# A change to a kernel

A Trainium2 kernel in Tile. Each change is traced through the code before it is run; then its result is given, and at the end why.

## The inputs

From the reference program:

~~~python
D_MODEL = 2048
BATCH = 1
SEQ = 1024
DEPTH = 1
D_MIX = D_MODEL
D_GMLP = D_MIX // 2
D_LRU = D_MIX - D_GMLP
CHUNK = 128
GMLP_HEAD_DIM = 128
N_GMLP_HEADS = D_GMLP // GMLP_HEAD_DIM
LRU_BLOCK = 128
N_LRU_BLOCKS = D_LRU // LRU_BLOCK
CONV_WIDTH = 4
LRU_C = 8.0
D_PLE = 256
EPS = 1e-6
D_IN_PROJ = 3 * D_GMLP + 2 * D_LRU
kernel_name = "hymba_gmlp_rglru_sandwich_ple"
_first_inputs = setup_inputs
_narrow_inputs = setup_inputs
~~~

The reference program's inputs, by name, type and shape:

~~~text
x: float32 [1, 1024, 2048]
p: float32 [1, 1, 1024, 256]
pre_g: float32 [1, 2048]
w_in: float32 [1, 2048, 5120]
gmlp_ln_g: float32 [1, 1024]
gmlp_ln_b: float32 [1, 1024]
gmlp_ws: float32 [1, 8, 128, 128]
gmlp_bs: float32 [1, 8, 128]
conv_w: float32 [1, 4, 1, 1024]
conv_b: float32 [1, 1024]
w_a: float32 [1, 8, 128, 128]
b_a: float32 [1, 8, 128]
w_x: float32 [1, 8, 128, 128]
b_x: float32 [1, 8, 128]
lam: float32 [1, 1024]
gmlp_out_g: float32 [1, 1024]
lru_out_g: float32 [1, 1024]
w_out: float32 [1, 2048, 2048]
post_g: float32 [1, 2048]
w_pe: float32 [1, 256, 2048]
w_pg: float32 [1, 2048, 2048]
~~~

## The kernel

This version passes the check below.

~~~python
from contextlib import ExitStack
import concourse.bass as bass
import concourse.tile as tile
from concourse import mybir
from concourse.masks import make_identity
from concourse._compat import with_exitstack
F32 = mybir.dt.float32
F32R = mybir.dt.float32r
AF = mybir.ActivationFunctionType
ALU = mybir.AluOpType
P = 128
T = 1024
D = 2048
TH = 512
NH = 8
NC = 4
EPS = 1e-6
N_RAW = 5
N_HL = 3
N_ACT = 32
N_LD = 4
N_H = 8
_COLS = [("pre_g", 16), ("ln_g", 8), ("ln_b", 8), ("conv_w", 32), ("conv_b", 8), ("b_a", 8),
         ("b_x", 8), ("lam", 8), ("gmlp_out_g", 8), ("lru_out_g", 8), ("post_g", 16)]
_OFF = {}
_n = 0
for _name, _w in _COLS:
    _OFF[_name] = _n
    _n += _w
NCOL = _n
TWOS = (2, 2, 2, 2)
ONES = (1,) * 8
SET1 = (2, 2, 2, 1, 1)
W_AHEAD = 2
A_AHEAD = 3
@with_exitstack
def block_kernel(ctx: ExitStack, tc: tile.TileContext, xq, pT, w_v, w_l1, w_l2, w_u1, w_u2, w_o4, w_o1, w_o2, w_g4, w_g1,
                 w_g2, w_e, wsT, w_ax, cols, bs, outq):
    nc = tc.nc
    cpool = ctx.enter_context(tc.tile_pool(name="const", bufs=1))
    pool = ctx.enter_context(tc.tile_pool(name="work", bufs=1))
    zp = ctx.enter_context(tc.tile_pool(name="zp", bufs=8, space=bass.MemoryType.PSUM))
    dpool = ctx.enter_context(tc.tile_pool(name="spill", bufs=1, space=bass.MemoryType.DRAM))
    HALF = [slice(0, TH), slice(TH, T)]
    load, store = nc.sync, nc.scalar
    def dram(name, *shape):
        return dpool.tile(list(shape), F32, name=name)
    def quarters(name):
        return [[dram(f"{name}{q}_{c}", P, 2, TH) for c in range(NC)] for q in range(4)]
    xn_d, y_d, yn_d, o_d, h_d = (quarters(n) for n in ("xn", "y", "yn", "o", "h"))
    m_d = [[dram(f"m{h}_{j}", P, TH) for j in range(2)] for h in range(NH)]
    def parts(name, n, names):
        return [{k: dram(f"{name}{u}_{k}", P, TH) for k in names} for u in range(n)]
    cv = cpool.tile([P, NCOL], F32, name="cv")
    ones_r = cpool.tile([P, P], F32R, name="ones_r")
    ones = ones_r.bitcast(F32)
    ident = cpool.tile([P, P], F32, name="ident")
    def col(name, i):
        o = _OFF[name] + i
        return cv[:, o:o + 1]
    def t_raw():
        return pool.tile([P, T], F32, tag="raw", bufs=N_RAW, name="w_raw")
    def t_act(name, dtype=F32, shape=(P, 2, TH)):
        return pool.tile(list(shape), dtype, tag="act", bufs=N_ACT, name=name)
    def t_ld(name, shape=(P, 2, TH), dtype=F32):
        return pool.tile(list(shape), dtype, tag="ld", bufs=N_LD, name=name)
    def t_h(name):
        return pool.tile([P, TH], F32, tag="h", bufs=N_H, name=name)
    def psum(name="z"):
        return zp.tile([P, TH], F32, tag="z", name=name)
    def sub(out, a, b, engine=None):
        (engine or nc.vector).tensor_tensor(out=out, in0=a, in1=b, op=ALU.subtract)
    def add(out, a, b, engine=None):
        (engine or nc.vector).tensor_tensor(out=out, in0=a, in1=b, op=ALU.add)
    def mul(out, a, b, engine=None):
        (engine or nc.vector).tensor_tensor(out=out, in0=a, in1=b, op=ALU.mult)
    def copy(out, src):
        nc.scalar.activation(out=out, in_=src, func=AF.Copy)
    def split(hi, lo, src):
        copy(hi, src)
        sub(lo, src, hi.bitcast(F32))
    def rsqrt_small(dst, src, n):
        s = cpool.tile([P, n], F32, tag=f"rs_s{n}", bufs=2, name="rs_s")
        nc.scalar.activation(out=s, in_=src, func=AF.Sqrt)
        nc.vector.reciprocal(out=dst, in_=s)
        mul(s, dst, dst)
        mul(s, s, src)
        nc.vector.tensor_scalar(out=s, in0=s, scalar1=-0.5, scalar2=1.5, op0=ALU.mult, op1=ALU.add)
        mul(dst, dst, s)
    def rms_small(accs, n, dst):
        m = dst.shape[1]
        ps = psum("g")
        for j in range(m):
            for i, acc in enumerate(accs):
                nc.tensor.matmul(ps[:, j:j + 1], lhsT=acc[:, j * P:(j + 1) * P], rhs=ones[:, 0:1],
                                 start=i == 0, stop=i == len(accs) - 1)
        v = cpool.tile([P, m], F32, tag=f"rms_v{m}", bufs=2, name="rms_v")
        nc.vector.tensor_scalar(out=v, in0=ps[:, 0:m], scalar1=1.0 / n, scalar2=EPS,
                                op0=ALU.mult, op1=ALU.add)
        rsqrt_small(dst, v, m)
    def spread(src, dst):
        hi = cpool.tile([P, 4], F32R, tag="sp_hi", bufs=2, name="sp_hi")
        lo = cpool.tile([P, 4], F32R, tag="sp_lo", bufs=2, name="sp_lo")
        split(hi, lo, src)
        dgs = []
        for r in (hi, lo):
            dgs.append(pool.tile([P, 4, P], F32R, tag="h", bufs=N_H, name="diag"))
            nc.vector.tensor_tensor(out=dgs[-1], in0=ident.unsqueeze(1).broadcast_to([P, 4, P]),
                                    in1=r.bitcast(F32).unsqueeze(2).broadcast_to([P, 4, P]), op=ALU.mult)
        yield 1
        ps = psum("g")
        for i, dg in enumerate(dgs):
            nc.tensor.matmul(ps, lhsT=ones_r, rhs=dg.rearrange("p a b -> p (a b)"),
                             start=i == 0, stop=i == 1)
        copy(dst, ps)
    def add_sq(acc, src, first, tmp=None):
        if first:
            nc.scalar.activation(out=acc, in_=src, func=AF.Square)
        else:
            tmp = t_h("sq") if tmp is None else tmp
            nc.scalar.activation(out=tmp, in_=src, func=AF.Square)
            add(acc, acc, tmp)
    smalls = {}
    def norm(accs, n, s, j, wait):
        yield wait
        for acc in accs[1:]:
            add(accs[0], accs[0], acc)
        hi, lo = (pool.tile([P, TH], F32R, tag="h", bufs=N_H, name="sq" + k) for k in "hl")
        split(hi, lo, accs[0])
        yield 1
        ps, v, r, dst = psum("g"), t_h("var"), t_h("std"), pool.tile([P, TH], F32, tag="s", bufs=4, name="s")
        for i, a in enumerate((hi, lo)):
            nc.tensor.matmul(ps, lhsT=ones_r, rhs=a, start=i == 0, stop=i == 1)
        nc.vector.tensor_scalar(out=v, in0=ps, scalar1=1.0 / n, scalar2=EPS, op0=ALU.mult, op1=ALU.add)
        nc.scalar.activation(out=r, in_=v, func=AF.Sqrt)
        if j:
            yield 1
        nc.vector.reciprocal(out=dst, in_=r)
        mul(r, dst, dst)
        mul(r, r, v)
        nc.vector.tensor_scalar(out=r, in0=r, scalar1=-0.5, scalar2=1.5, op0=ALU.mult, op1=ALU.add)
        mul(dst, dst, r)
        s[j] = dst
    def norm_x(accs, n, s, j, wait):
        yield wait
        small = cpool.tile([P, 4], F32, tag="small", bufs=4, name="small")
        smalls[j] = small
        rms_small(accs, n, small)
        yield 1
        dst = pool.tile([P, TH], F32, tag="s", bufs=4, name="s")
        yield from spread(small, dst)
        s[j] = dst
    marks, steps, tasks, early = [], [], [], {}
    def load_late(out, src):
        ins = load.dma_start(out=out, in_=src)
        if marks:
            tc.add_manual_dep(ins.ins, marks[-1].ins.name,
                              mybir.DependencyInfo(mybir.DependencyClass.Sync, mybir.DependencyReason.DATA),
                              reason="load_late")
    def spawn(task):
        wait(task, [0, task])
    def wait(task, entry):
        n = next(task, None)
        if n is not None:
            entry[0] = n
            tasks.append(entry)
    def tick():
        for entry in tasks[:]:
            entry[0] -= 1
            if entry[0] <= 0 and entry in tasks:
                tasks.remove(entry)
                wait(entry[1], entry)
    def has(d, j):
        while j not in d:
            assert tasks, j
            print("forced", j, len(marks))
            tick()
        return d[j]
    class Step:
        def __init__(self, load, prep, mm, post=None, acts=()):
            self.load, self.prep, self.mm, self.post, self.acts = load, prep, mm, post, list(acts)
            self.raws, self.hl, self.lead = None, None, A_AHEAD
            steps.append(self)
    def prepare(m):
        for f in steps[m].acts:
            f()
        steps[m].acts = ()
    def issue():
        n = 0
        while n < len(steps):
            for m in range(n, min(n + W_AHEAD + 2, len(steps))):
                if steps[m].raws is None:
                    steps[m].raws = steps[m].load()
                if steps[m].hl is None and m <= n + W_AHEAD:
                    steps[m].hl = steps[m].prep(*steps[m].raws)
                if n == 0:
                    prepare(m)
            tick()
            for m in range(n, min(n + A_AHEAD + 1, len(steps))):
                if m - n <= steps[m].lead:
                    prepare(m)
            for f in early.get(n, ()):
                f()
            steps[n].mm(steps[n].hl)
            steps[n].hl = None
            if steps[n].post is not None:
                steps[n].post()
            n += 1
        while tasks:
            tick()
    def weights(src, start=False):
        raw = t_raw()
        if start:
            for c in HALF:
                load.dma_start(out=raw[:, c], in_=src[:, c])
        else:
            load.dma_start(out=raw, in_=src)
        return raw
    def heads(raw, start=False):
        hl = pool.tile([P, 2, T], F32R, tag="hl", bufs=N_HL, name="w_hl")
        for c in HALF if start else (slice(0, T),):
            split(hl[:, 0, c], hl[:, 1, c], raw[:, c])
        return hl
    class Acts:
        def __init__(self, name, fetch, t_d=None, made_t=False):
            self.fetch, self.made, self.made_t = fetch, {}, made_t
            self.t1_d, self.t2_d = t_d or [[dram(f"{name}t{n}_{c}", P, 2, TH) for c in range(NC)] for n in (1, 2)]
        def put(self, v, c, src):
            a = t_act("a" + v + "h", F32R), t_act("a" + v + "l", F32R)
            split(a[0], a[1], src)
            self.made[v, c] = a
        def again(self, d, c):
            t = t_ld("t")
            load_late(t, d[c])
            return t
        def make(self, v, c):
            if (v, c) in self.made:
                return
            if v in ("11", "21"):
                self.put(v, c, self.fetch({"11": 0, "21": 2}[v], c))
            elif v in ("T1", "T2") and self.made_t:
                self.put(v, c, self.again(self.t2_d if v == "T2" else self.t1_d, c))
            elif v in ("T1", "T2"):
                x11, x12 = self.fetch(0, c), self.fetch(1, c)
                sub(x11, x12, x11)
                x22 = self.fetch(3, c)
                t2 = t_ld("t2")
                sub(t2, x22, x11)
                store.dma_start(out=self.t2_d[c], in_=t2)
                self.put("T2", c, t2)
                store.dma_start(out=self.t1_d[c], in_=x11)
                self.put("T1", c, x11)
            elif v in ("T3", "22"):
                x12, x22 = self.fetch(1, c), self.fetch(3, c)
                sub(x12, x22, x12)
                self.put("T3", c, x12)
                self.put("22", c, x22)
            else:
                x21, t2 = self.fetch(2, c), self.again(self.t2_d, c)
                sub(x21, x21, t2)
                self.put("T4", c, x21)
        def calls(self, v, cs):
            return [lambda v=v, c=c: self.make(v, c) for c in cs]
    class Acts3(Acts):
        def make(self, v, c):
            if (v, c) in self.made:
                return
            if v in ("T1", "T2"):
                x11, x12 = self.fetch(0, c), self.fetch(1, c)
                sub(x12, x12, x11)
                self.put("T1", c, x12)
                x22 = self.fetch(3, c)
                sub(x22, x22, x12)
                store.dma_start(out=self.t2_d[c], in_=x22)
                self.put("T2", c, x22)
            elif v == "T4":
                x21, t2 = self.fetch(2, c), self.again(self.t2_d, c)
                sub(x21, x21, t2)
                self.put("T4", c, x21)
            else:
                Acts.make(self, v, c)
    class Group:
        def __init__(self, w, n, acts):
            self.w, self.n, self.acts = w, n, acts
            self.raws, self.s_d = {}, None
        def step(self, get, v, j, qs, prep, fresh=True, post=None):
            m = 8 // self.n
            def mm(hl):
                pss = get()
                for i in range(m):
                    kp = j * m + i
                    a = [x[:, kp % 2] for x in self.acts.made[v, kp // 2]]
                    for n, (w, x) in enumerate(((0, 0), (1, 0), (0, 1))):
                        for u, ps in enumerate(pss):
                            o = (i * self.n + u) * P
                            ins = nc.tensor.matmul(ps, lhsT=hl[:, w, o:o + P], rhs=a[x],
                                                   start=fresh and kp == 0 and n == 0,
                                                   stop=kp == 7 and n == 2, skip_group_check=True)
                            if (i, n, u) == (0, 0, 0):
                                marks.append(ins)
            def loads():
                return [weights(self.s_d[j] if q == "s" else self.w[j, q]) for q in qs]
            return Step(loads, prep, mm, (lambda: [f() for f in post]) if post else None,
                        self.acts.calls(v, range(j * m // 2, (j * m + m + 1) // 2)))
        def bank(self):
            pss = []
            def get():
                if not pss:
                    pss.extend(psum() for _ in range(self.n))
                return pss
            return get
        def each(self, f, get, last):
            return [lambda u=u: f(u, get()[u]) for u in range(self.n)] if last else []
        def set1a(self, p1):
            tiles, end = range(self.n), self.n - 1
            self.pa = self.bank()
            for j in tiles:
                self.step(self.pa, "11", j, (0,), heads, True,
                          self.each(p1, self.pa, j == end))
        def set1b(self, p2):
            tiles, end = range(self.n), self.n - 1
            pb = self.bank()
            for j in tiles:
                self.step(pb, "21", j, (1,), heads, True, self.each(p2, pb, j == end))
        def set1c(self, u2):
            tiles, end = range(self.n), self.n - 1
            def prep(a21, a22, a11, j):
                add(a21, a21, a22)
                sub(a22, a21, a11)
                if self.s_d is None:
                    self.raws["s1", j] = a21
                else:
                    store.dma_start(out=self.s_d[j], in_=a21)
                return heads(a22)
            for j in tiles:
                self.step(self.pa, "T2", j, (2, 3, 0), lambda *a, j=j: prep(*a, j), False, self.each(u2, self.pa, j == end))
        def set1d(self, u4):
            tiles, end = range(self.n), self.n - 1
            for j in tiles:
                self.step(self.pa, "T1", j, ("s",) if self.s_d else (),
                          lambda *s1, j=j: heads(*s1 or (self.raws.pop(("s1", j)),)), False,
                          self.each(u4, self.pa, j == end))
        def alone_6(self, p6):
            pb, end = self.bank(), self.n - 1
            def prep(a21, a22, a11, j):
                add(a21, a21, a22)
                sub(a22, a21, a11)
                self.raws["s1", j] = a21
                return heads(a22)
            for j in range(self.n):
                self.step(pb, "T2", j, (2, 3, 0), lambda *a, j=j: prep(*a, j), True, self.each(p6, pb, j == end))
        def alone_5(self, p5):
            pb, end = self.bank(), self.n - 1
            for j in range(self.n):
                self.step(pb, "T1", j, (), lambda j=j: heads(self.raws.pop(("s1", j))), True,
                          self.each(p5, pb, j == end))
        def set2_7(self, p7):
            self.pa = self.bank()
            def prep(a11, a21):
                sub(a11, a11, a21)
                self.raws["s3"] = a11
                return heads(a11)
            self.step(self.pa, "T3", 0, (0, 2), prep, True, self.each(p7, self.pa, True))
        def s4(self, a12):
            add(a12, a12, self.raws.pop("s3"))
            return a12
        def set2_4(self, p74, late, hold=False):
            def prep(a22=None, a12=None):
                if late:
                    return heads(self.raws.pop("22"))
                hl = heads(a22)
                t = self.raws["s4"] = t_act("s4", shape=(P, T)) if hold else a12
                sub(t, a12, a22)
                if hold:
                    spawn(summed())
                return hl
            def summed():
                yield 1
                self.s4(self.raws["s4"])
            self.step(self.pa, "T4", 0, () if late else (3, 1), prep, False, self.each(p74, self.pa, True))
        def set2_3(self, p3, late, hold=False):
            pb = self.bank()
            def prep(a12=None, a22=None):
                if late:
                    self.raws["22"] = a22
                    sub(a12, a12, a22)
                else:
                    a12 = self.raws.pop("s4")
                return heads(a12 if hold else self.s4(a12))
            self.step(pb, "22", 0, (1, 3) if late else (), prep, True, self.each(p3, pb, True))
    def groups(w, sizes, acts):
        at = 0
        for n in sizes:
            yield at, Group(w[at:at + n], n, acts)
            at += n
    sums = [0]
    def sum_places(n):
        sums[0] += 1
        return [dram(f"s{sums[0]}_{j}", P, T) for j in range(n)]
    def set1(w, at, sizes, acts, make, lead=2, early_half=False):
        both = []
        for n in sizes:
            both.append((Group(w[at:at + n], n, acts), make(at, n)))
            at += n
        more = list(both)
        def one(k):
            for g, f in more[:1]:
                if k:
                    g.set1b(f.p2)
                    more.pop(0)
                else:
                    g.set1a(f.p1)
        for k in (0, 1) * lead:
            one(k)
        for g, f in both[:-2]:
            g.set1c(f.u2)
            one(0)
            g.set1d(f.u4)
            one(1)
        for g, f in both[-2:]:
            if early_half:
                g.s_d = sum_places(g.n)
            g.set1c(f.u2)
        for g, f in both[-2:]:
            g.set1d(f.u4)
    def ahead(at, calls):
        for i, f in enumerate(calls):
            early.setdefault(at[i * len(at) // len(calls)], []).append(f)
    class First1:
        def __init__(self, d, at, done):
            self.d, self.at, self.done, self.t = d, at, done, {}
        def p1(self, u, ps):
            self.t[u] = t_h("c11")
            copy(self.t[u], ps)
        def p2(self, u, ps):
            t = self.t[u]
            add(t, t, ps)
            self.done(self.at + u, t)
        def put(self, k, u, ps):
            t = t_h(k)
            copy(t, ps)
            store.dma_start(out=self.d[self.at + u][k], in_=t)
        def u2(self, u, ps):
            self.put("u2", u, ps)
        def u4(self, u, ps):
            self.put("u4", u, ps)
    class Units:
        def __init__(self, name, w4, w1, w2, acts, done, held=()):
            self.d = parts(name, NH, ("p1", "u2", "u4"))
            self.w4, self.w1, self.w2 = w4, w1, w2
            self.acts, self.done, self.held, self.t = acts, done, held, {}
        def set_a(self):
            for n in (0, 4):
                g = Group(self.w4[n:n + 4], 4, self.acts)
                g.set1b(lambda u, ps, n=n: self.p2(n + u, ps))
                g.set1a(lambda u, ps, n=n: self.p1(n + u, ps))
        def p2(self, u, ps):
            self.t[u] = t_h("c11")
            copy(self.t[u], ps)
        def p1(self, u, ps):
            p1, t = t_h("p1"), self.t.pop(u)
            copy(p1, ps)
            store.dma_start(out=self.d[u]["p1"], in_=p1)
            add(t, t, ps)
            self.done(u, 0, t)
        def set_b(self):
            for at, m in [(0, 2)] + [(u, 1) for u in range(2, NH)]:
                g = Group((self.w1 if m == 2 else self.w2)[at:at + m], m, self.acts)
                n = len(steps)
                g.alone_6(lambda u, ps, at=at: self.p6(at + u, ps))
                g.alone_5(lambda u, ps, at=at: self.p5(at + u, ps))
                steps[n].acts.extend(lambda u=u: self.load1(u) for u in range(at, at + m))
        def load1(self, u):
            self.t[u] = t_h("p1")
            load_late(self.t[u], self.d[u]["p1"])
        def p6(self, u, ps):
            t = self.t[u]
            add(t, t, ps)
            store.dma_start(out=self.d[u]["u2"], in_=t)
        def p5(self, u, ps):
            t = t_h("u4")
            add(t, self.t.pop(u), ps)
            store.dma_start(out=self.d[u]["u4"], in_=t)
        def set_c(self):
            gs = [Group(self.w2[u:u + 1], 1, self.acts) for u in range(NH)]
            hold = self.held
            free = [u for u in range(2, NH) if u not in hold]
            order = [(7, 0), (3, 0), (7, 1), (3, 1), (4, 0), (4, 1)]
            order += [(k, u) for u in free for k in (7, 3, 4)]
            for us in (hold[:2], hold[2:]):
                order += [(k, u) for k in (7, 4) for u in us]
            f = {7: lambda u: gs[u].set2_7(lambda _, ps: self.p7(u, ps)),
                 4: lambda u: gs[u].set2_4(lambda _, ps: self.p74(u, ps), u not in hold, u in hold),
                 3: lambda u: gs[u].set2_3(lambda _, ps: self.p3(u, ps), u not in hold, u in hold)}
            for k, u in order + [(3, u) for u in hold]:
                n = len(steps)
                f[k](u)
                if k == 7:
                    steps[n].acts.append(lambda u=u: self.load3(u))
                self.also(steps[n], k, u)
        def also(self, step, k, u):
            pass
        def load3(self, u):
            self.t[u] = t_act("u42")
            for i, k in enumerate(("u4", "u2")):
                load_late(self.t[u][:, i], self.d[u][k])
        def p7(self, u, ps):
            t = t_h("c22")
            add(t, self.t[u][:, 0], ps)
            self.done(u, 3, t)
        def p74(self, u, ps):
            t = self.t[u][:, 1]
            add(t, t, ps)
            self.done(u, 2, t)
        def p3(self, u, ps):
            t = self.t[u][:, 0]
            add(t, t, ps)
            self.done(u, 1, t)
    store.dma_start(out=cv, in_=cols)
    make_identity(nc, ident)
    nc.vector.tensor_scalar(out=ones_r, in0=ident, scalar1=0.0, scalar2=1.0, op0=ALU.mult, op1=ALU.add)
    cs = cpool.tile([P, 8], F32, name="cs")
    ncs = cpool.tile([P, 8], F32, name="ncs")
    def softplus8():
        lam = cv[:, _OFF["lam"]:_OFF["lam"] + 8]
        y, z, z2, q = (cpool.tile([P, 8], F32, name=f"lam_{n}") for n in ("y", "z", "z2", "q"))
        nc.scalar.activation(out=y, in_=lam, func=AF.Abs)
        nc.scalar.activation(out=y, in_=y, func=AF.Exp, scale=-1.0)
        nc.vector.tensor_scalar(out=z, in0=y, scalar1=2.0, scalar2=None, op0=ALU.add)
        nc.vector.reciprocal(out=z, in_=z)
        mul(z, z, y)
        mul(z2, z, z)
        nc.vector.memset(q, 1.0 / 19.0)
        for d in (17, 15, 13, 11, 9, 7, 5, 3, 1):
            mul(q, q, z2)
            nc.vector.tensor_scalar(out=q, in0=q, scalar1=1.0 / d, scalar2=None, op0=ALU.add)
        mul(q, q, z)
        nc.vector.tensor_scalar(out=z2, in0=lam, scalar1=-1.0, scalar2=0.0, op0=ALU.mult, op1=ALU.max)
        nc.vector.scalar_tensor_tensor(out=q, in0=q, scalar=2.0, in1=z2, op0=ALU.mult, op1=ALU.add)
        nc.vector.tensor_scalar(out=cs, in0=q, scalar1=8.0, scalar2=None, op0=ALU.mult)
        nc.vector.tensor_scalar(out=ncs, in0=q, scalar1=-8.0, scalar2=None, op0=ALU.mult)
    xr, rb = {}, {}
    accx = [t_act("accx") for _ in range(2)]
    order = [(i, c) for i in range(2) for c in range(NC)]
    def load_x(q, c):
        t = xr[q, c] = t_act("xr")
        if (q, c) == (0, 0):
            for e in range(2):
                load.dma_start(out=t[:, e], in_=xq[q, c][:, e])
        else:
            load.dma_start(out=t, in_=xq[q, c])
    def square_x(q, c):
        j = q % 2
        if (q, c) == (j, 0):
            nc.scalar.activation(out=accx[j], in_=xr[q, c], func=AF.Square)
        else:
            tmp = t_ld("xsq")
            nc.scalar.activation(out=tmp, in_=xr[q, c], func=AF.Square)
            add(accx[j], accx[j], tmp)
    v_d = [dram(f"v{tb}", P, 2, TH) for tb in range(8)]
    st = cpool.tile([P, 8, 2, 6], F32, name="st")
    xs = {}
    def split_x(q, c):
        a = t_act("xsh", F32R), t_act("xsl", F32R)
        i = q // 2
        for e in range(2):
            g = col("pre_g", 8 * i + 2 * c + e)
            nc.scalar.activation(out=a[0][:, e], in_=xr[q, c][:, e], func=AF.Copy, scale=g)
            nc.vector.scalar_tensor_tensor(out=a[1][:, e], in0=xr[q, c][:, e], scalar=g,
                                           in1=a[0][:, e].bitcast(F32), op0=ALU.mult, op1=ALU.subtract)
        xs[0] = a
    def v_pass(j, n):
        pss = []
        def mm(i, c, hl, a):
            if not pss:
                pss.extend(psum() for _ in range(4))
            for e in range(2):
                for m, (x, w) in enumerate(((0, 0), (0, 1), (1, 0))):
                    for b, ps in enumerate(pss):
                        ins = nc.tensor.matmul(ps, lhsT=a[x][:, e, b * P:(b + 1) * P],
                                               rhs=hl[:, w, e * TH:(e + 1) * TH],
                                               start=(i, c, e, m) == (0, 0, 0, 0),
                                               stop=(i, c, e, m) == (1, NC - 1, 1, 2))
                        if (e, m, b) == (0, 0, 0):
                            marks.append(ins)
        def out(b):
            has(rb, j)
            t = t_h("v")
            nc.scalar.activation(out=t, in_=pss[b], func=AF.Gelu_apprx_tanh, scale=smalls[j][:, b:b + 1])
            nc.vector.bn_stats(out=st[:, 4 * j + b, n], in_=t)
            store.dma_start(out=v_d[4 * j + b][:, n], in_=t)
        def finish():
            yield 4 if n == 0 else 1
            for b in range(4):
                out(b)
        for i, c in order:
            first = (j, n, i, c) == (0, 0, 0, 0)
            a = []
            def acts(i=i, c=c, a=a):
                if n == 0 and j == 0:
                    load_x(2 * i, c)
                split_x(2 * i + j, c)
                a.extend(xs.pop(0))
                if n == 0:
                    square_x(2 * i + j, c)
                elif j == 0:
                    load_x(2 * i + 1, c)
            def post(i=i, c=c):
                if (i, c) == order[-1]:
                    if n == 0:
                        spawn(norm_x([accx[j][:, 0], accx[j][:, 1]], D, rb, j, 1))
                    spawn(finish())
            Step(lambda i=i, c=c, first=first: [weights(w_v[c, 2 * n + i], first)],
                 lambda raw, first=first: heads(raw, first),
                 lambda hl, i=i, c=c, a=a: mm(i, c, hl, a), post, [acts])
        return steps[-len(order):]
    def fetch_x(q, c):
        t = t_ld("xn")
        if (q, c) not in xr:
            load_late(t, xn_d[q][c])
            return t
        x = xr.pop((q, c))
        for e in range(2):
            nc.vector.scalar_tensor_tensor(out=t[:, e], in0=x[:, e],
                                           scalar=col("pre_g", 8 * (q // 2) + 2 * c + e),
                                           in1=has(rb, q % 2), op0=ALU.mult, op1=ALU.mult)
        store.dma_start(out=xn_d[q][c], in_=t)
        return t
    ax1 = Acts("x", fetch_x)
    v_pass(0, 0)
    v_pass(0, 1)
    first = len(steps)
    v_pass(1, 0)
    v_pass(1, 1)
    steps[first].acts.append(softplus8)
    ahead(range(first + 2, first + 10), ax1.calls("11", range(NC)) + ax1.calls("21", range(NC)))
    first = len(steps)
    l_d = parts("l", NH, ("c11", "u2", "u4"))
    u_d = parts("u", NH, ("p7", "p74", "p3"))
    set1(w_l1, 0, SET1, ax1, lambda at, n: First1(
        l_d, at, lambda u, t: store.dma_start(out=l_d[u]["c11"], in_=t)))
    def mixing():
        ws = pool.tile([P, NH, P], F32, tag="acc", bufs=1, name="ws")
        load_late(ws, wsT)
        for h in range(NH):
            nc.gpsimd.affine_select(out=ws[:, h], in_=ws[:, h], compare_op=ALU.is_ge, fill=0.0,
                                    base=0, pattern=[[1, P]], channel_multiplier=-1)
        mb = t_ld("mb", (P, NH, P))
        load_late(mb, bs.broadcast_to([P, NH * P]).rearrange("p (h t) -> p h t", h=NH))
        mv = cpool.tile([P, 8, 2], F32, name="mv")
        var = cpool.tile([P, 8], F32, name="var")
        rv = cpool.tile([P, 8], F32, name="rv")
        for tb in range(8):
            nc.vector.bn_aggr(out=mv[:, tb], in_=st[:, tb].rearrange("p a b -> p (a b)"))
        nc.vector.tensor_scalar(out=var, in0=mv[:, :, 1], scalar1=EPS, scalar2=None, op0=ALU.add)
        rsqrt_small(rv, var, 8)
        yield 2
        for n in range(2):
            ps = psum("g")
            nc.tensor.matmul(ps, lhsT=ones, rhs=ws[:, 4 * n:4 * n + 4, :], start=True, stop=True)
            for h in range(4 * n, 4 * n + 4):
                o = (h - 4 * n) * P
                nc.vector.scalar_tensor_tensor(out=mb[:, h], in0=ps[:, o:o + P], scalar=col("ln_b", h),
                                               in1=mb[:, h], op0=ALU.mult, op1=ALU.add)
        for n in range(4):
            gv = []
            for tb in (2 * n, 2 * n + 1):
                t = t_ld("gv", (P, T))
                load_late(t, v_d[tb].rearrange("p a b -> p (a b)"))
                nc.vector.tensor_scalar(out=t, in0=t, scalar1=mv[:, tb, 0:1],
                                        scalar2=rv[:, tb:tb + 1], op0=ALU.subtract, op1=ALU.mult)
                gv.append(t)
            yield 2
            for h in range(0, NH, 2):
                ps = psum("g")
                for k in range(2):
                    for i in range(2):
                        nc.tensor.matmul(ps[:, (2 * k + i) * P:(2 * k + i + 1) * P],
                                         lhsT=gv[i][:, (h + k) * P:(h + k + 1) * P], rhs=ws[:, h + k],
                                         start=True, stop=True)
                m = t_h("m")
                for k in range(2):
                    o = slice(2 * k * P, 2 * (k + 1) * P)
                    nc.vector.scalar_tensor_tensor(
                        out=m[:, o].rearrange("p (c t) -> p c t", c=2),
                        in0=ps[:, o].rearrange("p (c t) -> p c t", c=2), scalar=col("ln_g", h + k),
                        in1=mb[:, h + k].unsqueeze(1).broadcast_to([P, 2, P]), op0=ALU.mult, op1=ALU.add)
                    store.dma_start(out=m_d[h + k][n // 2][:, (n % 2) * 2 * P:(n % 2 + 1) * 2 * P], in_=m[:, o])
                if h % 4:
                    yield 1
    ax2 = Acts("x", fetch_x, (ax1.t1_d, ax1.t2_d))
    ahead(range(first - 2, first + 6, 2), ax1.calls("T2", range(NC)))
    ahead([first + 9], [lambda: spawn(mixing())])
    first = len(steps)
    ahead(range(first - 6, first - 1), ax2.calls("T3", range(NC)))
    acc = {}
    def new_acc(name):
        acc[name] = pool.tile([P, T], F32, tag="acc", bufs=1, name=name)
    class Lru:
        def __init__(self, b):
            self.b = b
        def load(self):
            b = self.b
            if b == 0:
                new_acc("b")
            self.xb, self.g = t_ld("xb"), t_act("gb")
            load_late(self.xb[:, 0], l_d[b]["c11"])
            load_late(self.xb[:, 1], l_d[b]["u4"])
            load_late(self.g[:, 0], l_d[b]["u2"])
            wg = cpool.tile([P, 2 * P], F32, tag="wg", bufs=1, name="wg")
            load_late(wg, w_ax[b])
            self.wgs = cpool.tile([P, 2, 2 * P], F32R, tag="wgs", bufs=1, name="wgs")
            split(self.wgs[:, 0], self.wgs[:, 1], wg)
        def p7(self, u, ps):
            add(self.g[:, 1], self.xb[:, 1], ps)
        def p74(self, u, ps):
            add(self.g[:, 0], self.g[:, 0], ps)
        def p3(self, u, ps):
            add(self.xb[:, 1], self.xb[:, 1], ps)
            spawn(self.rest())
        def rest(self):
            b, g = self.b, self.g.rearrange("p a b -> p (a b)")
            xb = self.xb.rearrange("p a b -> p (a b)")
            xc = t_act("xc", shape=(P, T))
            cw = [col("conv_w", 4 * b + j) for j in range(4)]
            nc.vector.tensor_scalar(out=xc, in0=xb, scalar1=cw[3], scalar2=col("conv_b", b),
                                    op0=ALU.mult, op1=ALU.add)
            for j in (2, 1, 0):
                n = 3 - j
                nc.vector.scalar_tensor_tensor(out=xc[:, n:], in0=xb[:, :T - n], scalar=cw[j],
                                               in1=xc[:, n:], op0=ALU.mult, op1=ALU.add)
            xch, xcl = t_act("xch", F32R, (P, T)), t_act("xcl", F32R, (P, T))
            split(xch, xcl, xc)
            yield 3 if 0 < b < NH - 1 else 5
            pss = {}
            for n in range(2):
                wh, wl = self.wgs[:, 0, n * P:(n + 1) * P], self.wgs[:, 1, n * P:(n + 1) * P]
                pss[n] = [psum("g") for _ in HALF]
                for m, (w, x) in enumerate(((wh, xch), (wh, xcl), (wl, xch))):
                    for ps, s in zip(pss[n], HALF):
                        nc.tensor.matmul(ps, lhsT=w, rhs=x[:, s], start=m == 0, stop=m == 2)
            r, i, th, q = xb, *(t_act(k, shape=(P, T)) for k in ("i", "th", "q"))
            for n, (dst, bias) in enumerate(((r, "b_a"), (i, "b_x"))):
                for ps, s in zip(pss[n], HALF):
                    nc.scalar.activation(out=dst[:, s], in_=ps, func=AF.Sigmoid, bias=col(bias, b))
            nc.scalar.activation(out=q, in_=g, func=AF.Sigmoid)
            nc.scalar.activation(out=th, in_=r, func=AF.Tanh, scale=cs[:, b:b + 1])
            mul(i, i, xc)
            mul(g, g, q)
            nc.scalar.activation(out=r, in_=r, func=AF.Exp, scale=ncs[:, b:b + 1])
            nc.scalar.activation(out=q, in_=r, func=AF.Square)
            nc.vector.scalar_tensor_tensor(out=th, in0=q, scalar=1.0, in1=th, op0=ALU.add, op1=ALU.mult)
            nc.scalar.activation(out=th, in_=th, func=AF.Sqrt)
            nc.vector.memset(th[:, 0:1], 1.0)
            mul(i, i, th)
            nc.vector.tensor_tensor_scan(out=q, data0=r, data1=i, initial=0.0, op0=ALU.mult, op1=ALU.add)
            mul(q, q, g)
            for j, c in enumerate(HALF):
                store.dma_start(out=y_d[2 + j][b // 2][:, b % 2], in_=q[:, c])
            add_sq(acc["b"], q, b == 0, th)
            if b == NH - 1:
                for j, c in enumerate(HALF):
                    spawn(norm([acc["b"][:, c]], D // 2, s_b, j, 6))
    s_b, s_a, s_o = {}, {}, {}
    def put_u(h, k):
        def f(u, ps):
            t = t_h(k)
            copy(t, ps)
            store.dma_start(out=u_d[h][k], in_=t)
        return f
    def for_u(at):
        return Group(w_u2[at:at + 1], 1, ax2), [put_u(at, k) for k in ("p7", "p74", "p3")]
    def for_l(at):
        l = Lru(at)
        return Group(w_l2[at:at + 1], 1, ax2), [l.p7, l.p74, l.p3, l.load]
    def late_two(*both):
        for g, f in both:
            n = len(steps)
            g.set2_7(f[0])
            steps[n].acts.extend(f[3:])
            g.set2_3(f[2], True)
        for g, f in both:
            g.set2_4(f[1], True)
    late_two(for_u(0), for_l(0))
    for at in range(1, NH):
        both = [for_u(at), for_l(at)]
        for g, f in both:
            n = len(steps)
            g.set2_7(f[0])
            steps[n].acts.extend(f[3:])
        for g, f in both:
            g.set2_4(f[1], False)
        for g, f in both:
            g.set2_3(f[2], False)
    ax3 = Acts("x", fetch_x, (ax1.t1_d, ax1.t2_d), made_t=True)
    ahead(range(len(steps) - 2, len(steps)), ax3.calls("11", range(NC)))
    class LastU:
        def __init__(self, at, n):
            self.at, self.n, self.t = at, n, {}
        def load(self, j):
            for n in range(self.n):
                h = self.at + n
                if j:
                    t = t_act("p37")
                    self.t[n, 1, "u"], self.t[n, 1, "g"] = t[:, 0], t[:, 1]
                    load_late(t[:, 0], u_d[h]["p3"])
                    load_late(t[:, 1], u_d[h]["p7"])
                    self.t[n, 1, "m"] = t_h("m")
                else:
                    t = t_act("p74m")
                    self.t[n, 0, "g"], self.t[n, 0, "m"] = t[:, 0], t[:, 1]
                    load_late(t[:, 0], u_d[h]["p74"])
                load_late(self.t[n, j, "m"], m_d[h][j])
        def gated(self, n, j):
            h = self.at + n
            m, u, g = (self.t.pop((n, j, k)) for k in ("m", "u", "g"))
            nc.scalar.activation(out=u, in_=u, func=AF.Gelu_apprx_tanh)
            nc.vector.scalar_tensor_tensor(out=m, in0=u, scalar=0.5, in1=m, op0=ALU.mult, op1=ALU.mult)
            nc.scalar.activation(out=u, in_=g, func=AF.Tanh, scale=0.5)
            nc.vector.scalar_tensor_tensor(out=g, in0=u, scalar=1.0, in1=g, op0=ALU.add, op1=ALU.mult)
            mul(m, m, g)
            store.dma_start(out=y_d[j][h // 2][:, h % 2], in_=m)
            if (h, j) == (0, 0):
                new_acc("a")
            if self.at < NH - 4:
                add_sq(acc["a"][:, HALF[j]], m, h == 0, u)
                return
            nc.scalar.activation(out=u, in_=m, func=AF.Square)
            if h < NH - 2:
                add(acc["a"][:, HALF[j]], acc["a"][:, HALF[j]], u)
                return
            squares_a[j].append(u)
            if h == NH - 1:
                spawn(norm([acc["a"][:, HALF[j]], *squares_a[j]], D // 2, s_a, j, 3))
        def p1(self, n, ps):
            self.t[n, 0, "u"] = t_h("u0")
            copy(self.t[n, 0, "u"], ps)
        def p2(self, n, ps):
            add(self.t[n, 0, "u"], self.t[n, 0, "u"], ps)
        def u2(self, n, ps):
            g = self.t[n, 0, "g"]
            add(g, g, ps)
            self.gated(n, 0)
        def u4(self, n, ps):
            u, g = self.t[n, 1, "u"], self.t[n, 1, "g"]
            add(g, g, ps)
            add(u, u, ps)
            self.gated(n, 1)
    squares_a = {0: [], 1: []}
    lasts = []
    def last_u(at, n):
        lasts.append(LastU(at, n))
        return lasts[-1]
    first = len(steps)
    set1(w_u1, 0, TWOS, ax3, last_u, early_half=True)
    for l, ns in zip(lasts, ((8, 12), (16, 20), (24, 28), (26, 30))):
        for j, n in enumerate(ns):
            steps[first + n].acts.append(lambda l=l, j=j: l.load(j))
    def scale(t, gs, s):
        for e, g in enumerate(gs):
            nc.vector.scalar_tensor_tensor(out=t[:, e], in0=t[:, e], scalar=g, in1=s, op0=ALU.mult, op1=ALU.mult)
    normed = set()
    def fetch_y(q, c):
        t = t_ld("y")
        if (q, c) in normed:
            load_late(t, yn_d[q][c])
            return t
        normed.add((q, c))
        load_late(t, y_d[q][c])
        i, j = q // 2, q % 2
        s = has(s_b if i else s_a, j)
        scale(t, [col("lru_out_g" if i else "gmlp_out_g", 2 * c + e) for e in range(2)], s)
        store.dma_start(out=yn_d[q][c], in_=t)
        return t
    started, squares = set(), {0: [], 1: []}
    def done_o(u, q, t):
        store.dma_start(out=o_d[q][u // 2][:, u % 2], in_=t)
        j = q % 2
        if u >= NH - 2 and q > 0:
            sq = t_h("sq")
            nc.scalar.activation(out=sq, in_=t, func=AF.Square)
            squares[j].append(sq)
            if len(squares[j]) == (2, 4)[j]:
                spawn(norm([acc["o"][:, HALF[j]], *squares[j]], D, s_o, j, 1))
            return
        if not started:
            new_acc("o")
        add_sq(acc["o"][:, HALF[j]], t, j not in started)
        started.add(j)
    def three_sets(units, acts, late, at21, at11, at_t):
        first = len(steps)
        units.set_a()
        for n in range(late):
            steps[first + n].lead = n + 1
        ahead([first + n for n in at21], acts.calls("21", range(NC)))
        ahead([first + n for n in at11], acts.calls("11", range(NC)))
        ahead([first + n for n in at_t], acts.calls("T2", range(NC)))
        first = len(steps)
        units.set_b()
        ahead(range(first, first + 12, 3), acts.calls("T3", range(NC)))
        first = len(steps)
        units.set_c()
        ahead(range(first - 1, first + 3), acts.calls("T4", range(NC)))
    ay = Acts3("y", fetch_y)
    three_sets(Units("ou", w_o4, w_o1, w_o2, ay, done_o, (4, 5, 6, 7)), ay, 0, range(-8, -4), range(0, 4), range(3, 15, 3))
    normed_h = set()
    x2 = {}
    def load_x2(q, c):
        x2[q, c] = t_raw().rearrange("p (a b) -> p a b", a=2) if q % 2 else t_act("x2")
        load_late(x2[q, c], xq[q, c])
    def fetch_h(q, c):
        t = t_ld("h")
        if (q, c) in normed_h:
            load_late(t, h_d[q][c])
            return t
        normed_h.add((q, c))
        i, j = q // 2, q % 2
        load_late(t, o_d[q][c])
        if (q, c) not in x2:
            load_x2(q, c)
        x = x2.pop((q, c))
        scale(t, [col("post_g", 8 * i + 2 * c + e) for e in range(2)], has(s_o, j))
        add(t, t, x)
        store.dma_start(out=h_d[q][c], in_=t)
        return t
    ah = Acts3("h", fetch_h)
    pa = []
    def make_p():
        for k in range(2):
            t = t_ld("p")
            load_late(t, pT[k].rearrange("p (j t) -> p j t", j=2))
            pa.append((t_act("pah", F32R), t_act("pal", F32R)))
            split(pa[k][0], pa[k][1], t)
    class OutUnits(Units):
        def __init__(self):
            Units.__init__(self, "zu", w_g4, w_g1, w_g2, ah, self.out)
            self.z_d = [dram(f"z{u}", P, TH) for u in range(NH)]
            self.h, self.hl, self.e = {}, {}, {}
        def also(self, step, k, u):
            if k == 3:
                return
            if k == 7:
                step.acts.append(lambda: self.load_e(u))
            step.acts.append(lambda: self.load_h(u, k == 7))
            mm = step.mm
            step.mm = lambda hl: (self.beside(u, k == 7), mm(hl))
        def load_e(self, u):
            if not pa:
                make_p()
            raw = t_raw()
            load_late(raw[:, 0:TH], w_e[u])
            self.hl[u] = t_act("we", F32R)
            split(self.hl[u][:, 0], self.hl[u][:, 1], raw[:, 0:TH])
        def load_h(self, u, j):
            t = t_ld("hz")
            for i in range(2):
                load_late(t[:, i], h_d[2 * i + j][u // 2][:, u % 2])
                self.h[u, 2 * i + j] = t[:, i]
            if j == 0:
                self.t[u, "c11"] = t_h("c11")
                load_late(self.t[u, "c11"], self.z_d[u])
        def beside(self, u, j):
            for i in range(2):
                ps = self.e[u, 2 * i + j] = psum("e")
                for k in range(2):
                    o = (2 * i + k) * P
                    for n, (w, x) in enumerate(((0, 0), (1, 0), (0, 1))):
                        nc.tensor.matmul(ps, lhsT=self.hl[u][:, w, o:o + P], rhs=pa[k][x][:, j],
                                         start=k == 0 and n == 0, stop=k == 1 and n == 2)
            if j == 0:
                self.out(u, 0, self.t.pop((u, "c11")))
        def out(self, u, q, t):
            if (u, q) not in self.e:
                store.dma_start(out=self.z_d[u], in_=t)
                return
            nc.scalar.activation(out=t, in_=t, func=AF.Sigmoid)
            mul(t, t, self.e.pop((u, q)))
            add(t, t, self.h.pop((u, q)))
            store.dma_start(out=outq[q, u], in_=t)
    first = len(steps)
    ahead(range(first - 6, first - 2), [lambda q=q, c=c: load_x2(q, c) for q in (2, 0) for c in range(NC)])
    three_sets(OutUnits(), ah, 3, range(-1, 3), range(3, 7), range(4, 16, 3))
    issue()
def kernel(**inputs):
    import numpy as np
    import concourse.bacc as bacc
    from concourse.bass_utils import run_bass_kernel_spmd
    f = {k: np.asarray(v) for k, v in inputs.items()}
    def units(n1, n2, k1, k2, sizes):
        tiles = []
        at = 0
        for n in sizes:
            m = 8 // n
            for j in range(n):
                kq = []
                for w in (n1, n2):
                    for k in (k1, k2):
                        a = w[k + j * m * P:k + (j + 1) * m * P, at * P:(at + n) * P]
                        kq.append(a.reshape(m, P, n * P).transpose(1, 0, 2).reshape(P, T))
                tiles.append(np.stack(kq))
            at += n
        return np.stack(tiles)
    w_in = f["w_in"][0]
    w_out = f["w_out"][0]
    w_pg = f["w_pg"][0]
    u, v, ga, xb, gb = (w_in[:, 1024 * i:1024 * (i + 1)] for i in range(5))
    wv = []
    for j in range(4):
        wv.append(np.stack([v[k + 256 * j:k + 256 * (j + 1), n:n + 512].reshape(2, P, 512)
                            .transpose(1, 0, 2).reshape(P, T) for n in (0, 512) for k in (0, 1024)]))
    o_n = (w_out[:, :1024], w_out[:, 1024:], 0, 1024)
    g_n = (w_pg[:, :1024], w_pg[:, 1024:], 0, 1024)
    cols = {
        "pre_g": f["pre_g"][0].reshape(16, P).T,
        "ln_g": f["gmlp_ln_g"][0].reshape(8, P).T,
        "ln_b": f["gmlp_ln_b"][0].reshape(8, P).T,
        "conv_w": f["conv_w"][0].reshape(4, 8, P).transpose(2, 1, 0).reshape(P, 32),
        "conv_b": f["conv_b"][0].reshape(8, P).T,
        "b_a": f["b_a"][0].T,
        "b_x": f["b_x"][0].T,
        "lam": f["lam"][0].reshape(8, P).T,
        "gmlp_out_g": f["gmlp_out_g"][0].reshape(8, P).T,
        "lru_out_g": f["lru_out_g"][0].reshape(8, P).T,
        "post_g": f["post_g"][0].reshape(16, P).T,
    }
    arrays = {
        "xq": f["x"][0].T.reshape(2, 4, 2, P, 2, TH).transpose(0, 4, 1, 3, 2, 5).reshape(4, 4, P, 2, TH),
        "pT": f["p"][0, 0].T.reshape(2, P, T),
        "w_v": np.stack(wv),
        "w_l1": units(xb, gb, 0, 1024, SET1),
        "w_l2": units(xb, gb, 0, 1024, ONES),
        "w_u1": units(u, ga, 0, 1024, TWOS),
        "w_u2": units(u, ga, 0, 1024, ONES),
        "w_o4": units(*o_n, (4, 4)),
        "w_o1": units(*o_n, TWOS[:1]),
        "w_o2": units(*o_n, ONES),
        "w_g4": units(*g_n, (4, 4)),
        "w_g1": units(*g_n, TWOS[:1]),
        "w_g2": units(*g_n, ONES),
        "w_e": f["w_pe"][0].reshape(2, P, 2, NH, P).transpose(3, 1, 2, 0, 4).reshape(NH, P, TH),
        "wsT": f["gmlp_ws"][0].transpose(2, 0, 1),
        "w_ax": np.concatenate([f["w_a"][0], f["w_x"][0]], axis=2),
        "cols": np.concatenate([cols[n] for n, _ in _COLS], axis=1),
        "bs": f["gmlp_bs"][0].reshape(1, NH * P),
    }
    arrays = {k: np.ascontiguousarray(v) for k, v in arrays.items()}
    nc = bacc.Bacc("TRN2", target_bir_lowering=False, num_devices=1, dynamic_dma_scratch_size=1024)
    args = [nc.dram_tensor(k, v.shape, mybir.dt.from_np(v.dtype), kind="ExternalInput").ap()
            for k, v in arrays.items()]
    args.append(nc.dram_tensor("outq", (4, NH, P, TH), F32, kind="ExternalOutput").ap())
    with tile.TileContext(nc) as tc:
        block_kernel(tc, *args)
    r = run_bass_kernel_spmd(nc, [arrays], core_ids=[0])
    out = r.results[0]["outq"].reshape(2, 2, NH, P, TH)
    return np.ascontiguousarray(out.transpose(1, 4, 0, 2, 3).reshape(T, D)).reshape(1, T, D)
~~~

## The check

Each version is built for the chip and then run in the instruction-level simulator with its race detector on. The run must end, and the outputs must be finite and agree with the reference within bounds. A version can fail by a data race, a semaphore race, a deadlock, NaN or inf, wrong values, a read of memory that it has not written, or a refusal by the build. The simulator fills memory that was never written with NaN and refuses most reads of bytes that still belong to an earlier tile. Tile gives a tile its slot at its first write; tiles of one tag take their slots in the order in which the code first writes them, while other ready work may be reordered; a deadlock over slots is found when the kernel is built.

## Change 1, to the kernel above

~~~diff
--- before.py
+++ after.py
@@ -859,19 +859,27 @@
     def scale(t, gs, s):
         for e, g in enumerate(gs):
             nc.vector.scalar_tensor_tensor(out=t[:, e], in0=t[:, e], scalar=g, in1=s, op0=ALU.mult, op1=ALU.mult)
-    normed = set()
-    def fetch_y(q, c):
-        t = t_ld("y")
-        if (q, c) in normed:
-            load_late(t, yn_d[q][c])
+    class Fetch:
+        def __init__(self, name, src_d, done_d, make):
+            self.name, self.src_d, self.done_d, self.make_one = name, src_d, done_d, make
+            self.pend, self.normed = {}, set()
+        def begin(self, q, c):
+            if (q, c) not in self.pend:
+                t = self.pend[q, c] = t_ld(self.name)
+                load_late(t, (self.done_d if (q, c) in self.normed else self.src_d)[q][c])
+        def __call__(self, q, c):
+            self.begin(q, c)
+            t = self.pend.pop((q, c))
+            if (q, c) not in self.normed:
+                self.normed.add((q, c))
+                self.make_one(q, c, t)
+                store.dma_start(out=self.done_d[q][c], in_=t)
             return t
-        normed.add((q, c))
-        load_late(t, y_d[q][c])
+    def normed_y(q, c, t):
         i, j = q // 2, q % 2
         s = has(s_b if i else s_a, j)
         scale(t, [col("lru_out_g" if i else "gmlp_out_g", 2 * c + e) for e in range(2)], s)
-        store.dma_start(out=yn_d[q][c], in_=t)
-        return t
+    fetch_y = Fetch("y", y_d, yn_d, normed_y)
     started, squares = set(), {0: [], 1: []}
     def done_o(u, q, t):
         store.dma_start(out=o_d[q][u // 2][:, u % 2], in_=t)
@@ -888,41 +896,36 @@
         add_sq(acc["o"][:, HALF[j]], t, j not in started)
         started.add(j)
     def three_sets(units, acts, late, at21, at11, at_t):
+        def made(v, at, qs, lead=2):
+            at = list(at)
+            ahead([n - lead for n in at], [lambda c=c: [acts.fetch.begin(q, c) for q in qs] for c in range(NC)])
+            ahead(at, acts.calls(v, range(NC)))
         first = len(steps)
         units.set_a()
         for n in range(late):
             steps[first + n].lead = n + 1
-        ahead([first + n for n in at21], acts.calls("21", range(NC)))
-        ahead([first + n for n in at11], acts.calls("11", range(NC)))
-        ahead([first + n for n in at_t], acts.calls("T2", range(NC)))
+        made("21", [first + n for n in at21], (2,))
+        made("11", [first + n for n in at11], (0,))
+        made("T2", [first + n for n in at_t], (0, 1, 3))
         first = len(steps)
         units.set_b()
-        ahead(range(first, first + 12, 3), acts.calls("T3", range(NC)))
+        made("T3", range(first, first + 12, 3), (1, 3))
         first = len(steps)
         units.set_c()
-        ahead(range(first - 1, first + 3), acts.calls("T4", range(NC)))
+        made("T4", range(first - 1, first + 3), (2,))
     ay = Acts3("y", fetch_y)
     three_sets(Units("ou", w_o4, w_o1, w_o2, ay, done_o, (4, 5, 6, 7)), ay, 0, range(-8, -4), range(0, 4), range(3, 15, 3))
-    normed_h = set()
     x2 = {}
     def load_x2(q, c):
         x2[q, c] = t_raw().rearrange("p (a b) -> p a b", a=2) if q % 2 else t_act("x2")
         load_late(x2[q, c], xq[q, c])
-    def fetch_h(q, c):
-        t = t_ld("h")
-        if (q, c) in normed_h:
-            load_late(t, h_d[q][c])
-            return t
-        normed_h.add((q, c))
+    def normed_h(q, c, t):
         i, j = q // 2, q % 2
-        load_late(t, o_d[q][c])
+        scale(t, [col("post_g", 8 * i + 2 * c + e) for e in range(2)], has(s_o, j))
         if (q, c) not in x2:
             load_x2(q, c)
-        x = x2.pop((q, c))
-        scale(t, [col("post_g", 8 * i + 2 * c + e) for e in range(2)], has(s_o, j))
-        add(t, t, x)
-        store.dma_start(out=h_d[q][c], in_=t)
-        return t
+        add(t, t, x2.pop((q, c)))
+    fetch_h = Fetch("h", o_d, h_d, normed_h)
     ah = Acts3("h", fetch_h)
     pa = []
     def make_p():
~~~

### Trace

1. The diff, hunk by hunk.
 - `fetch_y` becomes a `Fetch` object. `begin` takes a tile of tag "ld" (4 slots, `N_LD = 4`), loads it from `y_d` or `yn_d` and parks it in `pend`. `__call__` pops it, normalises it once and stores it to `yn_d`.
 - `three_sets` gains `made`. It registers `begin` for the listed quarters two steps before each `make` call, for "21" (q 2), "11" (q 0), "T2" (q 0, 1, 3), "T3" (q 1, 3) and "T4" (q 2).
 - `fetch_h` becomes a `Fetch` over `o_d` and `h_d`; `normed_h` scales first, then fetches x2 if needed and adds it.
 - No PSUM bank, hand-written semaphore or operand shape changes. The pool tag touched is "ld".

2. Operands and sources. Does the normalisation still compute the same? `scale(t, ...)` followed by `add(t, t, x2.pop((q, c)))` works on the same tile with the same factors, and the store to `done_d` follows. A later fetch loads `done_d` because `normed` is set in the pop. Values agree.

3. Are the DRAM sources written before the earlier loads, in the y phase? Let F be the first step of `set_a`. The preceding `set1` over `TWOS` has 4 groups × 4 sets × 2 steps = 32 steps.
 - `y_d[2]` is begun at F-10..F-7, some 22 steps after the last `Lru`, whose `rest` writes it within a few ticks.
 - `y_d[0][3]` is written after index 27 (F-5) and begun at F+1.
 - `y_d[1][3]` is written after F-1; q 1 is begun from F+1 on.
 Each write precedes its read in code, so Tile orders it.

4. In the y phase, can five pending tiles jam four slots? At F+1 the early list begins (0,3), makes "11" c=1, then begins (0,0) again, (1,0) and (3,0), while (0,2) is still pending. That is five tiles. The last, (3,0), waits for (0,2), which is released by `make("11", 2)` at F+2. That call needs only `s_a[0]`, act slots and `pre`-existing data, nothing from (3,0). T2 c=0 is made at F+3. The later T2 begins, at F+4, F+7 and F+10, hold three tiles each, and each is made before the next set. This closes.

5. Can a make be reached through `prepare` before its `begin` is registered to run? In `issue`, `prepare(m)` for m up to n+3 runs before `for f in early.get(n, ())`. For y, "21" is made at F-8..F-5 while `prepare` reaches it from F-3. "11" is made at F..F+3 while `prepare` reaches step F+4 at F+1, when c=0 is already made, and so on. For T4 with C the first step of `set_c`, step (4,0) is C+4, prepared at C+1. The begins ran at C-3..C, so c=2 and c=3 are popped there. Nothing is left over in y.

6. The same question for h. Let H be the first step of its `set_a`. The call is `three_sets(OutUnits(), ah, 3, range(-1, 3), range(3, 7), range(4, 16, 3))`.
 - `late` is 3, so `steps[first + n].lead = n + 1` gives leads 1, 2, 3 to H, H+1, H+2. At n = H-1 the test `m - n <= steps[m].lead` is 1<=1, 2<=2, 3<=3, so all three are prepared at H-1.
 - "21" begins run in the early lists of H-3, H-2, H-1, H for c = 0..3.
 - At H-1, `prepare` makes "21" c=0 and c=1 from their parked tiles. For c=2 nothing is parked, so `__call__` begins, pops and normalises it itself.
 - Then the early list of H-1 runs `begin(2, 2)`. The key is not in `pend`, so a new "ld" tile is loaded from `h_d[2][2]` and parked. Call it G1.
 - At H, `prepare(H+3)` makes "21" c=3 itself; the early list then parks G2 = (2,3).

7. Who pops G1 and G2? `make("21", c)` returns at once because `(v, c) in self.made`. The next fetch of q 2 is in "T4", near the start of `set_c`, 32 steps after H. Two of the four slots are therefore held until T4, and T4 needs `again(self.t2_d, c)`, which T2 stores.

8. "11" of h. Its steps are H+4..H+7, so `prepare` makes c=0 at H+1, c=1 at H+2, c=2 at H+3 and c=3 at H+4. The begins are in the early lists of those same steps, after `prepare`.
 - H+1: `prepare` loads, uses and frees (0,0). The early list parks a second (0,0), L0, from `h_d`.
 - H+2: `prepare` does the same with (0,1). The early list parks L1 = (0,1). Then the T2 begin for c=0 runs: (0,0) is in `pend` and is skipped; (1,0) and (3,0) want new tiles.

9. Slots in first-write order:
 - G1, then the working (2,3), then G2: two slots stay held.
 - working (0,0), freed, then L0: third slot held.
 - working (0,1) in the fourth slot, freed, then L1: fourth slot held.
 - (1,0): no slot is free.
 What frees one?
 - L0 is read only in `make("T2", 0)` by `sub(x12, x12, x11)`, where x11 is L0 and x12 is the tile (1,0). That instruction needs (1,0) loaded.
 - L1 is read in T2 c=1, whose x12 is (1,1), an "ld" tile first written later than (1,0).
 - G1 and G2 are read by T4 c=2 and c=3, after T2's store to `t2_d`.
 So (1,0) waits for L0, and L0's release waits for a reader of (1,0).

10. Could reordering open the ring? First writes of tag "ld" follow code order, so no later tile can step in, and each of the four holders depends on a tile not yet placed. Earlier "ld" tiles do not help: the working ones are already consumed, and (2,0) and (2,1) were popped by "21" c=0 and c=1. No schedule frees a slot.

11. Remaining h sources: `o_d[2][3]` is written after (4,7), at H-5, and read no earlier than `prepare` at H. `o_d[1]` is complete after H-1 and begun at H+2. `h_d` reads come after their stores in code. No unwritten read arises there.

12. Weighing. The y phase holds, with five tiles pending at one point but a clear release. In h, the small leads and the default lead of 3 make "21" and "11" run before their begins, which leaves G1, G2, L0 and L1 parked in all four slots when (1,0) needs one. This is certain on every schedule and is found while slots are placed, so the forecast is a deadlock reported by the build, before any value is computed.

Verdict before the run: it deadlocks (chance of passing: 4 in 100).

### Result

The version deadlocked.

~~~text
DeadlockException: Deadlock detected!
Tile h_9158 (needed by I-9159, InstDMACopy from kernel.py::155) is waiting for a slot of tag 'ld' of pool 'work' (bufs=4); all of that tag's slots are held by h_9003, h_9057, h_9110, h_9156.
If the tiles on a line above must be live at the same time, raise bufs= for their tag or give some of them another tag.
  line 1054, in kernel: with tile.TileContext(nc) as tc:
~~~

## Trying a fix

Steps 6 to 9 found this: h_9158 is the tile (1,0), and holders h_9003, h_9057, h_9110 and h_9156 are G1, G2, L0 and L1. The repair must stop `made` from beginning fetches for operands that `prepare` has already made.

~~~diff
--- before.py
+++ after.py
@@ -899,5 +899,5 @@
         def made(v, at, qs, lead=2):
             at = list(at)
-            ahead([n - lead for n in at], [lambda c=c: [acts.fetch.begin(q, c) for q in qs] for c in range(NC)])
+            ahead([n - lead for n in at], [lambda c=c: [acts.fetch.begin(q, c) for q in qs if (v, c) not in acts.made] for c in range(NC)])
             ahead(at, acts.calls(v, range(NC)))
         first = len(steps)
~~~

No orphan of "21" or "11" remains, so T2 parks three tiles and "11" uses the fourth slot. The tightest place left is T4 of h: two "hz" tiles plus parked quarters fill the tag. The first "hz" goes free after the second step of `set_c`, the other after the fourth; neither needs T4, which the fifth step reads first. A pass is likely. Chance of passing: 86 in 100.

The patched version passed the check.

The run confirms that nothing else in the version fails the check; it was not run on a chip. The patch cures the fault: a begin is skipped once its operand is made, so no stray tile is parked. In the second phase it skips six begins, "21" c=2 and c=3 and all four of "11". Each of them came after its make, so no early load is lost: those six operands are fetched inside the call, as before the change. The word "must" before the patch is too strong: registering the six begins before `prepare` reaches them would also leave no stray tile of these keys, but no run tested whether four slots suffice for that.

## Why change 1 failed

The deciding rule is Tile's: a tile takes its slot at its first write, in code order within a tag, and keeps it until its last use. When `prepare` has already made an operand, the call registered for it returns at `if (v, c) in self.made` without a fetch. A tile begun for that call after the make therefore waits for some later fetch of the same quarter.

Before the change, `fetch_y` and `fetch_h` took their tile inside the call that used it, so no tile could outlive or miss its consumer.

On a chip. The build stops while the instructions are being ordered, so no program exists and nothing reaches a chip.

The trace in hindsight. The forecast of the trace was right, and steps 6 to 9 decided it. Step 12 is false in one part: the small leads, 1 and 2, do not make "21" overtake its begins. They hold "21" c=0 and c=1 back until their begins have run; the four stray tiles come from steps whose lead is 3.

The first result also settles step 4: since tiles of one tag are first written in code order, every earlier `y` tile had its slot, so five pending there was no jam. The value and source checks in steps 2, 3 and 11 were not run then, because the build stopped. The patched version ran to the end with the same normalisation and sources, and its pass agrees with them.

To carry over. When loads are begun ahead of a consumer that another path may run first, compare the step of each begin, and its place within the step, with the earliest point at which `prepare` can make the same key. Count any tile begun after that make as holding its slot until its last use after the next real pop.
